# A change to a kernel

A Trainium2 kernel in raw Bass. Each change is traced through the code before it is run; then its result is given, and at the end why.

## The inputs

From the reference program:

~~~python
D_MODEL = 1024
BATCH = 1
SEQ = 512
DEPTH = 2
N_MIXERS = 2
N_NSA_LAYERS = (DEPTH + N_MIXERS - 1) // N_MIXERS
N_DIFF_LAYERS = DEPTH // N_MIXERS
REL_BUCKETS = 32
REL_MAX_DIST = 128
N_BIAS_MAPS = 16
NSA_HEADS = 16
NSA_GROUPS = 4
NSA_HPG = NSA_HEADS // NSA_GROUPS
NSA_HEAD_DIM = D_MODEL // NSA_HEADS
NSA_WIDTH = NSA_HEADS * NSA_HEAD_DIM
NSA_KV = NSA_GROUPS * NSA_HEAD_DIM
CMP_BLOCK = 32
CMP_STRIDE = 16
CMP_HIDDEN = 2 * NSA_HEAD_DIM
SEL_BLOCK = 64
SEL_TOPK = 8
WINDOW = 512
NSA_QBLOCK = 64
NSA_SPLIT_SIZES = [NSA_WIDTH] + [NSA_KV] * 6 + [3 * NSA_HEADS, NSA_WIDTH]
NSA_IN = sum(NSA_SPLIT_SIZES)
DIFF_HEADS = 8
DIFF_HALF = D_MODEL // (2 * DIFF_HEADS)
DIFF_VDIM = 2 * DIFF_HALF
DIFF_WIDTH = DIFF_HEADS * DIFF_VDIM
DIFF_IN = 4 * DIFF_WIDTH
DIFF_QBLOCK = 128
NEG = -1e30
BIG = 1e9
EPS = 1e-6
GRID_W = 64
NA_WIN_ROWS = 8
NA_WIN_COLS = 16
NA_HEADS = 16
NA_HEAD_DIM = D_MODEL // NA_HEADS
MLA_HEADS = 16
MLA_Q_RANK = 384
MLA_KV_RANK = 256
MLA_NOPE = 64
def setup_inputs(seed=0):
    out = dict(first_inputs(seed))
    for name, value in second_inputs(seed + 1).items():
        if name != "x":
            out[name + "_2"] = value
    return out
def setup_inputs(seed=0):
    import zlib
    import numpy as np
    out = dict(_drawn_inputs(seed))
    spreads = {}
    factors = {'diff_lambda_k1': 3.055,
     'diff_lambda_k2': 2.743,
     'norm_g_2': 6.584,
     'na_rpb_2': 8.0,
     'mla_q_norm_2': 8.0,
     'mla_kv_norm_2': 8.0,
     'ple_norm_2': 115.894}
    for name, (base, spread) in spreads.items():
        noise = np.random.default_rng([zlib.crc32(name.encode()), seed]).standard_normal(out[name].shape)
        drawn = base * np.exp(spread * noise) if base else spread * noise
        out[name] = __import__('jax').numpy.asarray(drawn.astype(out[name].dtype))
    for name, factor in factors.items():
        out[name] = (out[name] * factor).astype(out[name].dtype)
    return out
~~~

## The kernel

This version passes the check below. Parts that the changes do not touch are left out, as marked.

~~~python
from contextlib import ExitStack
import numpy as np
import concourse.bass as bass
from concourse import mybir
F32 = mybir.dt.float32
F32R = mybir.dt.float32r
ALU = mybir.AluOpType
ACT = mybir.ActivationFunctionType
AX = mybir.AxisListType.X
P = 128
D = 1024
T = 512
NT = T // P
KC = D // P
UNIT = 2048
EPS = 1e-6
BIG = 3.0e38
MASKED = -1e30
BUCKETS = 32
HEADS = 16
DIFF_HEADS = 8
LAMBDA_INIT = 0.8 - 0.6 * float(np.exp(-0.3))
SPAN = 1024
# ... lines 24 to 27 left out
Q_RANK, KV_RANK = 384, 256
ROPE = 32
PLE = 256
GATES = 3 * HEADS
RUNS = {}
N_UNITS = 0
# ... lines 34 to 40 stand in the diff
                      taken=sum(4 * r["parts"] for r in RUNS.values() if r["taker"] == taker),
                      others=sum(4 * r["parts"] for r in RUNS.values() if r["taker"] != taker))
    N_UNITS += blocks * len(nks)
# ... lines 44 to 51 stand in the diff
_run("diff_v", 2, (4, 4), 512, "tokens")
_run("diff_z", 2, (4, 4), 512, "features")
_run("diff_q", 2, (4, 4), 512, "features")
_run("diff_k", 2, (4, 4), 512, "features")
_run("diff_out", 2, (4, 4), 512, "tokens")
_run("na_v", 2, (4, 4), 512, "tokens")
_run("na_z", 2, (4, 4), 512, "features")
_run("na_q", 2, (4, 4), 512, "features")
_run("na_k", 2, (4, 4), 512, "features")
_run("na_out", 2, (4, 4), 512, "tokens")
_run("ple0_proj", 1, (2,), 1024, "tokens", parts=2)
_run("ple0_gate", 2, (4, 4), 512, "tokens")
# ... lines 64 to 74 left out
def _program(nc, A, out):
    with ExitStack() as ctx:
        def sb(name, cols, dt=F32):
            return ctx.enter_context(nc.sbuf_tensor(name, [P, cols], dt))
        def sem(name):
            return ctx.enter_context(nc.semaphore(name))
# ... lines 81 to 95 left out
        gate = sb("gate", NT * 48)
        subln = sb("subln", DIFF_HEADS)
        SLOTS = 3
        SLOT, BEFORE, NTH = list(range(SLOTS)), [None] * SLOTS, [0] * SLOTS
# ... lines 100 to 108 left out
        w_hi = [ring("w_hi", b, 0, UNIT, F32R) for b in range(SLOTS)]
        w_lo = [ring("w_lo", b, 1, UNIT, F32R) for b in range(SLOTS)]
# ... lines 111 to 120 left out
        split = nc.alloc_sbuf_tensor_at("split", [P, 6 * KC * T], F32R, offset=ARENA_AT)
        x_scratch = nc.dram_tensor("x_scratch", (T, D), F32, kind="Internal").ap()
        psum = ctx.enter_context(nc.psum_tensor("psum", [P, 8, 512], F32))
        def bank(n, width=512):
            return psum[:, n, 0:width]
# ... lines 126 to 130 left out
        w_high, w_ready = sem("w_high"), sem("w_ready")
        w_used = sem("w_used")
        bank_done = sem("bank_done")
        bank_free = {"act": sem("bank_free_act"), "dve": sem("bank_free_dve")}
# ... lines 135 to 144 left out
        split_hi = sem("split_hi")
        x_spilled, x_back = sem("x_spilled"), sem("x_back")
        block = ctx.enter_context(nc.Block())
        LAG = 3
        QH, QL, KH, KL, VH, VL = (n * KC * T for n in range(6))
        class Flow:
            def __init__(self, name, steps, branches, last=None):
# ... lines 152 to 155 left out
                self.scored, self.taken, self.exp = sem(f"{name}_scored"), sem(f"{name}_taken"), sem(f"{name}_exp")
# ... lines 157 to 230 left out
        def _(sp):
            def unit(n):
                sp.dma_start(w_raw[SLOT[n]][:], A["weights"][n]).then_inc(w_loaded[SLOT[n]], 16)
            for t in range(NT):
                sp.dma_start(x[:, t * D:(t + 1) * D], A["x"][t * P:(t + 1) * P]).then_inc(x_in[t], 16)
# ... lines 236 to 239 left out
            for n in range(SLOTS, N_UNITS):
                used, count = consumed(BEFORE[n])
                sp.wait_ge(used, count)
                for f in (nsa_flow, diff_flow, na_flow, mla_flow):
                    if n == RUNS[f.name + "_out"]["unit"] + 2:
                        sp.wait_ge(f.turned, f.steps * (1 if f is diff_flow else 2))
# ... lines 246 to 248 left out
            for t in range(NT):
                sp.wait_ge(chain_normed, final_chain.n + t + 1)
                sp.dma_start(out[t * P:(t + 1) * P, :], at(final_chain.xn + t * D, D)).then_inc(out_written, 16)
# ... lines 252 to 254 left out
        def split_high(act, n, part=0, parts=1):
            b = SLOT[n]
            act.wait_ge(w_loaded[b], 16 * (NTH[n] + 1))
            c = piece(part, parts)
            high = nc.scalar.activation(w_hi[b][:, c], w_raw[b][:, c], ACT.Copy)
            if part + 1 == parts:
                high.then_inc(w_high, 1)
        def split_low(pool, n, part=None, parts=4):
# ... lines 263 to 265 left out
            low = nc.gpsimd.tensor_tensor(w_lo[b][:, c], w_raw[b][:, c], w_hi[b][:, c].bitcast(F32), ALU.subtract)
            if part in (None, parts - 1):
                low.then_inc(w_ready, 1)
        def next_unit(run, i, a):
            return run["unit"] + len(run["nks"]) * (i if run["parts"] == run["blocks"] else 0) + a + 2
        def wait_bank(pe, run, i, j):
            other = "dve" if run["taker"] == "act" else "act"
            pe.wait_ge(bank_free[run["taker"]], run["taken"] + 4 * i + j + 1)
            pe.wait_ge(bank_free[other], run["others"] + j + 1)
# ... lines 275 to 277 left out
        def products(pe, run, i, a, j, banks=4, gated_by=None, between=None, base=0):
            w, nk, u = run["width"], run["nks"][a], len(run["nks"])
            wide = run["parts"] > run["blocks"]
            k0, first = run["k0"] + sum(run["nks"][:a]), 512 * i if wide else 0
            b = SLOT[run["unit"] + a + (0 if wide else u * i)]
            for k in range(nk):
                if between is not None and k == nk // 2:
                    between()
                if gated_by is not None and j == 0:
                    pe.wait_ge(gated_by.gated, gated_by.groups_until(k0 + k))
                for wl, ul in ((0, 1), (1, 0), (0, 0)):
# ... lines 289 to 291 left out
                    if gated_by is not None:
                        uu, at_u = split, at_u + (QL if ul else QH)
                    if wide:
                        uu, at_u = split, WIDE_FROM[run["name"]][ul] + k * T
                    c = k * w + first
                    if run["mode"] == "features":
                        rows = min(w, P)
                        lhs, rhs = ww[:, c + j * P:c + j * P + rows], uu[:, at_u:at_u + T]
                        dst = psum[0:rows, base + j, :]
                    else:
                        lhs, rhs = uu[:, at_u + j * P:at_u + (j + 1) * P], ww[:, c:c + min(w, 512)]
                        dst = bank(j, min(w, 512))
# ... lines 304 to 310 stand in the diff
                for a in range(1 if begun else 0, u):
# ... lines 312 to 320 stand in the diff
                        mm.then_inc(w_used, 1)
        def begin_last(pe, f):
            run = RUNS[f.last]
            pe.wait_ge(w_ready, run["unit"] + 3)
            for j in range(NT):
                mm = products(pe, run, 1, 0, j, base=4)
            mm.then_inc(w_used, 1)
        def last_keys(pe, f, j):
            run = RUNS[f.last]
            pe.wait_ge(w_ready, run["unit"] + 4)
            products(pe, run, 1, 1, j, base=4).then_inc(bank_done, 1)
        def last_taken(f, j):
            return 4 + RUNS[f.last]["taken"] + 4 + j + 1
        def last_keys_high(act, f, j):
            act.wait_ge(bank_done, 4 * (RUNS[f.last]["block"] + 1) + j + 1)
            at_ = KH + (4 + j) * T
            nc.scalar.activation(split[:, at_:at_ + T], bank(4 + j), ACT.Copy).then_inc(split_hi, 1)
        def last_keys_low(dve, f, nth, j):
            dve.wait_ge(split_hi, 4 * (nth + 1) + j + 1)
            hi_, lo_ = KH + (4 + j) * T, KL + (4 + j) * T
            nc.vector.tensor_tensor(split[:, lo_:lo_ + T], bank(4 + j), split[:, hi_:hi_ + T].bitcast(F32), ALU.subtract)\
                .then_inc(bank_free["dve"], 1)
        def project_pool(pool, name, ends=False):
            run = RUNS[name]
            for i in range(run["blocks"]):
# ... lines 346 to 352 stand in the diff
                for a in range(len(run["nks"])):
                    if a + 1 == len(run["nks"]) and take:
                        for j in range(banks):
                            act.wait_ge(bank_done, 4 * (run["block"] + i) + (j + 1 if banks == 4 else 4))
                            if halves:
# ... lines 358 to 364 stand in the diff
            split_next(act, name, 1, 0)
            for j in range(NT):
                if j == 2:
                    compress_turn_scalar(act)
                    split_next(act, name, 1, 1)
                act.wait_ge(bank_done, 4 * (run["block"] + 1) + j + 1)
                take(1, j).then_inc(bank_free["act"], 1)
        def project_vector(dve, name, take, banks=4, halves=False, only=None):
            run = RUNS[name]
            for i in only or range(run["parts"]):
                for j in range(banks):
                    dve.wait_ge(bank_done, 4 * (run["block"] + i) + (j + 1 if banks == 4 else 4))
                    take(i, j).then_inc(bank_free["dve"], 4 // banks if banks != 2 else 1 + 2 * j)
# ... lines 378 to 385 left out
        def split_features_act(high, scale=1.0):
            def take(i, j):
                at_ = high + j * T + i * 4 * T
                return nc.scalar.activation(split[:, at_:at_ + T], bank(j), ACT.Copy, scale=scale)
            return take
        def split_features_dve(name, nth, high, low, scale=1.0):
            def take(i, j):
                nc.vector.wait_ge(split_hi, 4 * (nth + i) + j + 1)
                hi_, lo_ = high + j * T + i * 4 * T, low + j * T + i * 4 * T
                return nc.vector.scalar_tensor_tensor(out=split[:, lo_:lo_ + T], in0=bank(j), scalar=scale,
                                                      in1=split[:, hi_:hi_ + T].bitcast(F32), op0=ALU.mult, op1=ALU.subtract)
            return take
# ... lines 398 to 402 left out
        def split_tokens_dve(nth, high, low):
            def take(i, j):
                nc.vector.wait_ge(split_hi, 4 * (nth + i) + j + 1)
# ... lines 406 to 421 left out
        def split_heads_dve(nth, place):
            def take(i, j):
                nc.vector.wait_ge(split_hi, 4 * (nth + i) + j + 1)
# ... lines 425 to 434 left out
        def near_query_dve(nth):
            def take(i, j):
                nc.vector.wait_ge(split_hi, 4 * (nth + i) + j + 1)
# ... lines 438 to 459 left out
        def load_gain(act, k):
            act.dma_start(gain[k % 2][:], bass.AP(A["gains"].tensor, k * D, [[0, P], [1, D]])).then_inc(gain_in[k % 2], 16)
# ... lines 462 to 483 left out
        def project_turning(pe, c, name, order):
            run = RUNS[name]
            for a, j, turning in order:
                pe.wait_ge(w_ready, run["unit"] + a + 1)
# ... lines 488 to 490 left out
                mm = products(pe, run, 0, a, j, between=None if turning is None else lambda: turn_tile(pe, c, turning))
                if a == 0 and j == 3:
                    mm.then_inc(w_used, 1)
                if a == 1:
                    mm.then_inc(bank_done, 1)
        def square_y(act, c, name, i, j):
            act.wait_ge(bank_done, 4 * (RUNS[name]["block"] + i) + j + 1)
            nc.scalar.activation(at(c.xn + j * D + i * 512, 512), bank(j), ACT.Square, scale=1 / 32,
                                 accum_out=stat_col(Y_LATE if i else Y_EARLY, j)).then_inc(chain_y_square, 1)
        def square_x(act, c, t):
            if c is first_chain:
                act.wait_ge(x_in[t], 16)
            elif c in ple_chains:
                act.wait_ge(bank_free["dve"], 4 + RUNS[("na_out", "mla_out")[ple_chains.index(c)]]["taken"] + 4 + t + 1)
            elif c.post is None:
                act.wait_ge(e_used, 8 * (c is final_chain) + 4 + 4 + t + 1)
# ... lines 507 to 515 left out
        def split_next(act, name, i, a):
            split_high(act, next_unit(RUNS[name], i, a))
# ... lines 518 to 570 left out
        def take_y(dve, c, i, j):
            dve.wait_ge(chain_y_square, c.y + 4 * i + j + 1)
            nc.vector.tensor_tensor(at(Y + j * D + i * 512), bank(j), gain[c.post % 2][:, i * 512:(i + 1) * 512], ALU.mult)\
                .then_inc(bank_free["dve"], 1)
        def add_y(dve, c, name, t):
            run = RUNS[name]
            dve.wait_ge(bank_free["dve"], 4 + run["taken"] + 4 + t + 1)
            dve.wait_ge(chain_y_rstd, c.n - NT + t + 1)
            nc.vector.scalar_tensor_tensor(out=x_tile(t, 0, D), in0=at(Y + t * D, D), scalar=stat_col(Y_RSTD, t),
                                           in1=x_tile(t, 0, D), op0=ALU.mult, op1=ALU.add).then_inc(chain_summed, 1)
# ... lines 581 to 611 left out
        def begin(eng, f):
            run = RUNS[f.name + "_out"]
            eng.wait_ge(bank_free["dve"], 4 + run["taken"] - (4 if f.last else 0))
            eng.wait_ge(bank_free["act"], 4 + run["others"])
        def score_bank(i, m, n):
            return bank(2 * (i % 2) + m, n)
        def exps(act, f, i):
# ... lines 619 to 621 left out
            for m in range(2):
                act.wait_ge(f.taken, 2 * i + m + 1)
                nc.scalar.activation(p_map(f, i, m, n), p_map(f, i, m, n), ACT.Exp, scale=-1.0, bias=stat_of(neg_max, i, m),
                                     accum_out=stat_of(row_sum, i, m)).then_inc(f.exp, 1)
        def first_output(pe, f, j):
            run = RUNS[f.name + "_out"]
            pe.wait_ge(w_ready, run["unit"] + 1)
            pe.wait_ge(f.taken, 2 * (f.steps - 2 + j // 2) + j % 2 + 1)
            mm = products(pe, run, 0, 0, j, gated_by=f)
            if j == 3:
                mm.then_inc(w_used, 1)
        def load_strips(act, f, u):
            if u >= 2:
                act.wait_ge(f.taken, 2 * 4 * f.branches * (u - 1))
# ... lines 636 to 655 left out
        def diff_tensor(pe, f):
            def scores(i):
                u, _, qt, _ = f.list[i]
                n = keys(f, i)
                if i >= 2:
                    pe.wait_ge(f.taken, 2 * i - 2)
                for nth, (a, b) in enumerate(((QL, KH), (QH, KL), (QH, KH))):
                    for m in range(2):
                        lhs = split[64 * m:64 * m + 64, a + u * T + qt * P:a + u * T + qt * P + P]
                        rhs = split[64 * m:64 * m + 64, b + u * T:b + u * T + n]
                        mm = nc.tensor.matmul(score_bank(i, m, n), lhs, rhs, start=(nth == 0), stop=(nth == 2))
                        if nth == 2:
                            mm.then_inc(f.scored, 1)
            def turn(i):
                n = keys(f, i)
                pe.wait_ge(f.p, i + 1)
                if i < 2:
                    pe.wait_ge(bank_free["dve"], last_taken(f, i))
# ... lines 674 to 678 left out
            def values(d):
# ... lines 680 to 685 left out
                for r in range(2):
                    kts = f.list[2 * d + r][3]
                    for kt in kts:
                        pt = pt_cols(2 * d + r, 0, 0).start + kt * P
                        v = kt * D + u * P
                        for nth, (buf, a) in enumerate(((u_lo, VH), (u_hi, VL), (u_hi, VH))):
                            mm = nc.tensor.matmul(head_bank(d, r), buf[:, pt:pt + P], split[:, a + v:a + v + P],
# ... lines 693 to 842 left out
        N_PCT, N_VZ, N_CK, N_PC, N_REP, N_OUT = 16384, 18432, 20480, 20608, 20608, 22656
# ... lines 844 to 847 left out
        def sum_place(f, g, rows=slice(0, P)):
            c = T + (g % 2) * 2 * P
            return out_place(f)[rows, c:c + 2 * P]
        def score_products(f, i, m):
            u, qt, n = f.list[i][0], f.list[i][2], keys(f, i)
            rows = slice(64 * m, 64 * m + 64)
# ... lines 854 to 898 left out
        def pair_tensor(pe, f):
            B = f.branches
            def scores(i):
                if f is nsa_flow and i < 2:
                    pe.wait_ge(bank_free["act"], 4 + RUNS["nsa_out"]["others"] - 2 + 2 * i)
                if i >= 2:
                    pe.wait_ge(f.taken, 2 * i - 2)
                products = [score_products(f, i, m) for m in range(2)]
                for nth in range(3):
                    for m in range(2):
                        mm = nc.tensor.matmul(score_place(f, i, m), *products[m][nth], start=(nth == 0),
                                              stop=(nth == 2 and f is not mla_flow))
                        if nth == 2 and f is not mla_flow:
                            mm.then_inc(f.scored, 1)
            def rotary_scores(steps):
# ... lines 914 to 917 left out
                for nth in range(3):
                    for i, m, pairs in products:
                        mm = nc.tensor.matmul(score_place(f, i, m), *pairs[nth], start=False, stop=(nth == 2))
                        if nth == 2:
                            mm.then_inc(f.scored, 1)
            def turn(i):
# ... lines 924 to 926 left out
                for m in range(2):
# ... lines 928 to 930 left out
                    elif f.last:
                        pe.wait_ge(bank_free["dve"], last_taken(f, m))
# ... lines 933 to 935 left out
            def values(d, m):
# ... lines 937 to 941 left out
                if f.last and m == 0 and g < 2:
                    pe.wait_ge(bank_free["dve"], last_taken(f, 2 + g))
# ... lines 944 to 947 left out
                for kt in order:
                    a, b = (tiles.index(kt) if kt in tiles else None for tiles in (few, more))
                    dst = o.rearrange("p (r c) -> p r c", r=2) if kt in shared else o[:, P:2 * P] if a is None else o[:, 0:P]
                    for nth, buf in enumerate((u_lo, u_hi)):
                        mm = nc.tensor.matmul(dst, value_place(f, d, m, kt), pt_pair(buf, d, m, a, b),
# ... lines 953 to 955 left out
                if f is nsa_flow and br == 0:
                    j, kv = u % 4, 2 * (u // 4) + m
                    for place in (N_PC, N_PCT):
                        c = place + kv * T + 2 * h * P
                        mm = nc.tensor.matmul(o, split[:, N_VZ + (kv * 4 + j) * P:N_VZ + (kv * 4 + j + 1) * P],
                                              split[:, c:c + 2 * P], start=False, stop=False, skip_group_check=True)
                mm.then_inc(f.pv, 1)
# ... lines 963 to 986 left out
        def pair_vector(dve, f):
            B = f.branches
            def score(i):
# ... lines 990 to 994 left out
                for m in range(2):
                    dve.wait_ge(f.scored, 2 * i + m + 1)
                    nc.vector.tensor_tensor_reduce(
                        out=p_map(f, i, m, n), in0=score_bank(i, m, n), in1=bias_of(f, i, m), scale=-1.0,
                        scalar=BIG, op0=ALU.add, op1=ALU.min, accum_out=stat_of(neg_max, i, m)).then_inc(f.taken, 1)
# ... lines 1000 to 1034 left out
        def pair_scalar(act, f):
# ... lines 1036 to 1043 left out
            def low_out(g):
# ... lines 1045 to 1047 left out
                nc.scalar.activation(out_place(f)[64:P, 0:T], psum[64:P, 6 + g % 2, :], ACT.Copy).then_inc(f.low_out, 1)
# ... lines 1049 to 1127 left out
        def load_compress(act):
            act.dma_start(at(N_CONST, 256), A["compress"]).then_inc(cmp_in, 16)
# ... lines 1130 to 1163 left out
        def setup_vector(dve):
            dve.sem_inc(bank_free["dve"], 4)
            dve.sem_inc(bank_free["act"], 4)
            dve.sem_inc(e_used, 4)
# ... lines 1168 to 1177 left out
            done("dve", nc.vector.tensor_tensor(neg_lam[:, 0:1], neg_lam[:, 3:4], neg_lam[:, 2:3], ALU.subtract))
            settle("dve", dve)
            done("dve", nc.vector.tensor_scalar(neg_lam[:, 0:1], neg_lam[:, 0:1], -LAMBDA_INIT, None, ALU.add))
        cmp_sum, cmp_in = sem("cmp_sum"), sem("cmp_in")
        cmp_x, cmp_hi, cmp_lo = sem("cmp_x"), sem("cmp_hi"), sem("cmp_lo")
        cmp_kv, cmp_kv_taken, cmp_s = sem("cmp_kv"), sem("cmp_kv_taken"), sem("cmp_s")
# ... lines 1184 to 1191 stand in the diff
        def hidden_of(side):
            return at(N_HID + side * PART, PART)
        def compress_blocks_vector(dve):
            dve.wait_ge(cmp_in, 32)
            dve.wait_ge(bank_free["dve"], 4 + RUNS["nsa_k"]["taken"] + 4)
# ... lines 1197 to 1203 left out
            act.wait_ge(cmp_x, 4)
            for q in range(4):
                nc.scalar.activation(x_part(q, 0), x_quarter(q), ACT.Copy).then_inc(cmp_hi, 1)
        def compress_low_vector(dve):
            for q in range(4):
# ... lines 1209 to 1236 stand in the diff
            for side in range(2):
                ins = nc.vector.tensor_tensor(hidden_of(side), bank(4 + side, PART), hidden_of(side), ALU.add)
            ins.then_inc(cmp_sum, 1)
        def compress_hidden_scalar(act):
            act.wait_ge(cmp_sum, 1)
            nc.scalar.activation(at(N_HID, 2 * PART), at(N_HID, 2 * PART), ACT.Silu).then_inc(cmp_x, 1)
        def compress_repeat_vector(dve):
            dve.wait_ge(cmp_x, 5)
            for g in range(4):
                q = 2 * (g % 2) + g // 2
                dst = at(N_REP + g * P, P).rearrange("p (j c) -> p j c", j=4)[:, :, 0:CMP]
                src = at(N_HID + PART + q * CMP, CMP).unsqueeze(1).to_broadcast([P, 4, CMP])
                nc.vector.tensor_copy(dst, src).then_inc(cmp_ck, 1)
        def compress_heads_tensor(pe):
            n = 4 * CMP
            pe.wait_ge(cmp_x, 5)
            nc.tensor.matmul(bank(6, n), w2_k, hidden_of(0), start=True, stop=True).then_inc(cmp_kv, 1)
            pe.wait_ge(cmp_ck, 4)
            for g in range(4):
                mm = nc.tensor.matmul(psum[:, 7, g * 64:(g + 1) * 64], at(N_REP + g * P, P), w2_v, start=True, stop=True)
            mm.then_inc(cmp_kv, 1)
# ... lines 1258 to 1273 left out
        def value_bank(j):
            return psum[32 * j:32 * j + 32, 7, 0:256].rearrange("p (k c) -> p k c", k=4)
# ... lines 1276 to 1281 left out
            for j in range(4):
                nc.vector.tensor_tensor(value_part(j, 1), value_bank(j), value_part(j, 0).bitcast(F32), ALU.subtract)\
                    .then_inc(cmp_kv_taken, 1)
        gates_done, gates_turned = sem("gates_done"), sem("gates_turned")
        def gates_of(eng_rows=GATES):
# ... lines 1287 to 1300 stand in the diff
            tr.then_inc(gates_turned, 1)
# ... lines 1302 to 1308 stand in the diff
                        rows = slice(64 * half, 64 * half + 64)
                        a, c = q + (4 * gp + j) * T + qt * P, N_CK + 64 * low + 32 * gp
                        o = (j * NT + qt) * 32
                        mm = nc.tensor.matmul(psum[:, 4 + 2 * gp + half, o:o + 32], split[rows, a:a + P],
                                              split[rows, c:c + 32], start=(nth == 0), stop=(nth == 2))
                        if j == 3 and qt == NT - 1 and nth == 2:
                            mm.then_inc(cmp_s, 1)
# ... lines 1316 to 1321 left out
        def compress_softmax_vector(dve):
# ... lines 1323 to 1343 left out
            dve.wait_ge(bank_free["act"], 4 + RUNS["nsa_gate"]["taken"] + 4)
# ... lines 1345 to 1369 left out
        def ple_tensor(pe, c, nth):
# ... lines 1371 to 1373 left out
            for i in range(2):
                pe.wait_ge(w_ready, run["unit"] + 1)
                for j in range(NT):
                    wait_bank(pe, run, i, j)
                    products(pe, run, i, 0, j).then_inc(bank_done, 1)
# ... lines 1379 to 1382 left out
        def residual_scalar(act, c, nth):
            name, proj = ("na_out", "mla_out")[nth], RUNS[f"ple{nth}_proj"]
# ... lines 1385 to 1389 left out
            def take_p(i, j):
                act.wait_ge(bank_done, 4 * (proj["block"] + i) + j + 1)
                nc.scalar.activation(at(PP + j * D + i * 512), bank(j), ACT.Copy).then_inc(bank_free["act"], 1)
# ... lines 1393 to 1409 left out
        def residual_vector(dve, c, nth):
            name = ("na_out", "mla_out")[nth]
            run = RUNS[name]
            def add_late(j):
                dve.wait_ge(bank_done, 4 * (run["block"] + 1) + j + 1)
                add_residual(1, j).then_inc(bank_free["dve"], 1)
# ... lines 1416 to 1449 left out
        def gate_scalar(act, c, nth):
            name = f"ple{nth}_gate"
            run = RUNS[name]
            def take(i, j):
                act.wait_ge(bank_done, 4 * (run["block"] + i) + j + 1)
                act.wait_ge(e_used, 8 * nth + 4 * i + j + 1)
                nc.scalar.activation(at(SIG + j * 512), bank(j), ACT.Sigmoid).then_inc(bank_free["act"], 1)
# ... lines 1457 to 1484 left out
        def gate_vector(dve, c, nth):
            run = RUNS[f"ple{nth}_gate"]
            def take(i, j):
                dve.wait_ge(bank_free["act"], 4 + run["taken"] + 4 * i + j + 1)
                nc.vector.tensor_tensor(at(SIG + j * 512), at(SIG + j * 512), at(PP + j * D + i * 512), ALU.mult).then_inc(e_mul, 1)
# ... lines 1490 to 1535 left out
        MLA_SCALE = (64 + ROPE) ** -0.5
# ... lines 1537 to 1543 left out
        def latent_squares(act):
            run = RUNS["mla_ckv"]
            for t in range(NT):
                act.wait_ge(bank_free["dve"], 4 + run["taken"] + t + 1)
# ... lines 1548 to 1593 left out
        def mla_rope_vector(dve):
# ... lines 1595 to 1601 left out
            dve.wait_ge(bank_free["dve"], 4 + run["taken"] + 4)
# ... lines 1603 to 1610 left out
        def mla_q_scalar(act):
            run = RUNS["mla_q"]
            for i in range(2):
                for j in range(NT):
                    act.wait_ge(bank_done, 4 * (run["block"] + i) + j + 1)
                    at_ = QH + j * T + i * 4 * T
                    nc.scalar.activation(split[:, at_:at_ + T], bank(j), ACT.Copy, scale=MLA_SCALE).then_inc(split_hi, 1)
# ... lines 1618 to 1622 left out
        def mla_q_vector(dve):
            halves = split_features_dve("mla_q", 20, QH, QL, MLA_SCALE)
# ... lines 1625 to 1629 left out
            for i in range(4):
                for j in range(NT):
                    dve.wait_ge(bank_done, 4 * (run["block"] + i) + j + 1)
                    if i < 2:
                        halves(i, j).then_inc(bank_free["dve"], 1)
                    elif i == 2:
                        nc.vector.scalar_tensor_tensor(out=rope_sum(j), in0=bank(j), scalar=MLA_SCALE, in1=COS,
                                                       op0=ALU.mult, op1=ALU.mult).then_inc(bank_free["dve"], 1)
                    else:
                        if j:
                            dve.wait_ge(rope_high, 2 + j)
                        nc.vector.scalar_tensor_tensor(out=at(ROPE_TMP), in0=bank(j), scalar=MLA_SCALE, in1=SIN,
                                                       op0=ALU.mult, op1=ALU.mult).then_inc(bank_free["dve"], 1)
                        dve.wait_ge(bank_free["dve"], 4 + run["taken"] + 4 * i + j + 1)
                        nc.vector.tensor_tensor(rope_sum(j), rope_sum(j), at(ROPE_TMP), ALU.add).then_inc(rope_high, 1)
                        if j:
                            low_rope(j - 1)
            low_rope(3)
        @block.tensor
        def _(pe):
            setup_tensor(pe)
            turn_tile(pe, first_chain, 0)
# ... lines 1652 to 1662 stand in the diff
            project_tensor(pe, "nsa_out", gated_by=nsa_flow, only=(0,), begun=True)
            project_tensor(pe, "nsa_out", gated_by=nsa_flow, only=(1,),
                           between={(1, 1, 3): lambda: turn_tile(pe, diff_chain, 0)})
            project_turning(pe, diff_chain, "diff_v", INTERLEAVED)
            project_tensor(pe, "diff_v", only=(1,))
            for name in ("diff_z", "diff_q"):
                project_tensor(pe, name)
            project_tensor(pe, "diff_k", only=(0,))
# ... lines 1671 to 1673 left out
            project_tensor(pe, "diff_out", gated_by=diff_flow, only=(0,), begun=True)
# ... lines 1675 to 1684 left out
            project_tensor(pe, "na_out", gated_by=na_flow, only=(1,),
                           between={(1, 1, 3): lambda: turn_tile(pe, ple_chains[0], 0)})
# ... lines 1687 to 1699 left out
            project_tensor(pe, "mla_out", gated_by=mla_flow, only=(1,),
                           between={(1, 1, 3): lambda: turn_tile(pe, ple_chains[1], 0)})
            ple_tensor(pe, ple_chains[1], 1)
            gate_tensor(pe, ple_chains[1], "ple1_gate", None)
        @block.scalar
        def _(act):
            setup_scalar(act)
            first_scalar(act)
            load_gain(act, 1)
            load_compress(act)
            setup_rows_scalar(act)
            project_scalar(act, "nsa_v", split_heads_act(by_group), halves=True)
# ... lines 1712 to 1725 stand in the diff
            project_scalar(act, "nsa_z", silu_x, only=(0,))
            compress_softmax_scalar(act)
            last_z_scalar(act, "nsa_z", silu_x)
            pair_scalar(act, nsa_flow)
            act.wait_ge(nsa_flow.taken, 2 * nsa_flow.steps)
            load_gain(act, 2)
            act.wait_ge(nsa_flow.gated, 2 * KC)
            for t in range(NT):
                act.dma_start(x[:, t * D:(t + 1) * D], A["x"][t * P:(t + 1) * P]).then_inc(x_back, 16)
            chain_scalar(act, diff_chain, "nsa_out")
            for r in range(8):
                rows = slice(r % 2 * 64, r % 2 * 64 + 64)
# ... lines 1738 to 1749 left out
            act.wait_ge(diff_flow.taken, 2 * diff_flow.steps)
# ... lines 1751 to 1753 left out
            for t in range(NT):
                act.dma_start(x[:, t * D:(t + 1) * D], x_scratch[t * P:(t + 1) * P]).then_inc(x_back, 16)
# ... lines 1756 to 1769 left out
            act.wait_ge(na_flow.taken, 2 * na_flow.steps)
# ... lines 1771 to 1773 left out
            for t in range(NT):
                act.dma_start(x[:, t * D:(t + 1) * D], x_scratch[t * P:(t + 1) * P]).then_inc(x_back, 16)
# ... lines 1776 to 1779 left out
            for t in range(NT):
                act.dma_start(x_scratch[t * P:(t + 1) * P], x[:, t * D:(t + 1) * D]).then_inc(x_spilled, 16)
# ... lines 1782 to 1789 left out
            for j in range(NT):
                latent_high(act, j)
                act.wait_ge(bank_done, 4 * (RUNS["mla_z"]["block"] + 1) + j + 1)
                silu_x(1, j).then_inc(bank_free["act"], 1)
            split_next(act, "mla_z", 1, 1)
            project_scalar(act, "mla_k", split_features_act(KH), halves=True)
            project_scalar(act, "mla_v", split_heads_act(by_head), halves=True)
# ... lines 1797 to 1801 left out
            for t in range(NT):
                act.dma_start(x[:, t * D:(t + 1) * D], x_scratch[t * P:(t + 1) * P]).then_inc(x_back, 16)
            load_p(act, 1)
            residual_scalar(act, ple_chains[1], 1)
            gate_scalar(act, final_chain, 1)
# ... lines 1807 to 1813 stand in the diff
            for name in ("diff_v", "diff_z", "diff_q"):
                project_pool(pool, name)
            project_pool(pool, "diff_k", ends=True)
            diff_pool(pool, diff_flow)
            chain_pool(pool, na_chain, "diff_out")
# ... lines 1819 to 1833 left out
        @block.vector
        def _(dve):
# ... lines 1836 to 1838 left out
            project_vector(dve, "nsa_v", split_heads_dve(0, by_group), halves=True)
            project_vector(dve, "nsa_k", to_features(N_KC), only=(0,))
            compress_blocks_vector(dve)
            compress_low_vector(dve)
            def low_keys(i, j):
                dve.wait_ge(split_hi, 4 + j + 1)
# ... lines 1845 to 1855 stand in the diff
            project_vector(dve, "diff_v", split_tokens_dve(4, VH, VL), halves=True)
            project_vector(dve, "diff_q", split_features_dve("q", 6, QH, QL, 0.125), halves=True)
            project_vector(dve, "diff_k", split_features_dve("k", 8, KH, KL), halves=True, only=(0,))
            diff_vector(dve, diff_flow)
            chain_vector(dve, na_chain, "diff_out", 2 * 16 * NT)
            project_vector(dve, "na_v", split_heads_dve(10, by_head), halves=True)
            project_vector(dve, "na_q", near_query_dve(12), halves=True)
            project_vector(dve, "na_k", split_features_dve("k", 14, KH, KL), halves=True, only=(0,))
# ... lines 1864 to 1884 left out
def _bias_rows(table):
# ... lines 1886 to 1891 left out
    rows = np.full((HEADS, SPAN), MASKED, np.float32)
# ... lines 1893 to 1912 left out
def _units(w, run):
    units = []
    for i in range(run["blocks"]):
        k = 0
        for nk in run["nks"]:
            part = w[k * P:(k + nk) * P, i * run["width"]:(i + 1) * run["width"]]
            u = np.zeros((P, UNIT), w.dtype)
            u[:, :nk * run["width"]] = part.reshape(nk, P, run["width"]).transpose(1, 0, 2).reshape(P, -1)
            units.append(u)
            k += nk
    return units
def _layout(inputs):
    f = {k: np.asarray(v) for k, v in inputs.items()}
    w = f["nsa_w_in"][0]
# ... lines 1927 to 1933 stand in the diff
        mats[f"diff_{name}"] = f["diff_w_in"][0][:, n * D:(n + 1) * D]
        mats[f"na_{name}"] = f["na_w_in_2"][0][:, n * D:(n + 1) * D]
    mats["diff_out"], mats["na_out"], mats["mla_out"] = f["diff_w_out"][0], f["na_w_out_2"][0], f["mla_w_out_2"][0]
    w = f["mla_w_in_2"][0]
    mats["mla_cq"], mats["mla_ckv"] = w[:, :Q_RANK], w[:, Q_RANK:Q_RANK + KV_RANK]
    r = w[:, Q_RANK + KV_RANK:Q_RANK + KV_RANK + ROPE]
    swapped = np.concatenate([r[:, 16:], r[:, :16]], 1)
    mats["mla_rope"] = np.concatenate([r] * 4 + [swapped] * 4, 1)
    mats["mla_z"] = w[:, Q_RANK + KV_RANK + ROPE:]
    q = f["mla_w_qb_2"][0].reshape(Q_RANK, HEADS, 96)
    stacked = np.array([4 * r + o for r in range(4) for o in (0, 2, 1, 3)])
    mats["mla_q"] = np.concatenate([
        q[:, :, :64].reshape(Q_RANK, D), q[:, stacked, 64:96].reshape(Q_RANK, 512),
        np.concatenate([q[:, stacked, 80:96], q[:, stacked, 64:80]], 2).reshape(Q_RANK, 512)], 1)
    k = f["mla_w_kvb_2"][0].reshape(KV_RANK, HEADS, P)
    mats["mla_k"], mats["mla_v"] = k[:, :, :64].reshape(KV_RANK, D), k[:, :, 64:].reshape(KV_RANK, D)
    for i in range(2):
# ... lines 1951 to 1960 stand in the diff
    latent[:Q_RANK], latent[Q_RANK:Q_RANK + KV_RANK] = f["mla_q_norm_2"][0], f["mla_kv_norm_2"][0]
    gains = [f["norm_pre"][0], f["norm_post"][0], f["norm_pre"][1], f["norm_post"][1], f["norm_g_2"][0],
             f["ple_norm_2"][0], f["norm_g_2"][1], latent, f["ple_norm_2"][1], f["final_norm_2"]]
    twice = lambda a: np.concatenate([a, a], 0)
    data = dict(
        x=f["x"][0], weights=np.stack(units), gains=np.stack(gains),
        subln=f["diff_subln"][0].reshape(DIFF_HEADS, P).T,
        compress=np.concatenate([twice(f["nsa_cmp_w2_k"][0].T).T, f["nsa_cmp_w2_v"][0],
                                 np.concatenate([f["nsa_cmp_pe_k"][0].T, f["nsa_cmp_pe_v"][0].T], 0), np.zeros((P, 32), w1.dtype)], 1),
        lambdas=np.concatenate([f[f"diff_lambda_{n}"] for n in ("q1", "k1", "q2", "k2")], 1),
# ... lines 1971 to 1984 left out
~~~

## The check

Each version is built for the chip and then run in the instruction-level simulator with its race detector on. The run must end, and the outputs must be finite and agree with the reference within bounds. A version can fail by a data race, a semaphore race, a deadlock, NaN or inf, wrong values, a read of memory that it has not written, or a refusal by the build. The simulator fills memory that was never written with NaN and refuses most reads of bytes that still belong to an earlier tile. The race detector takes semaphore waits and drains, with what follows from them, as order. Queue order serves between TensorE's matmuls and transposes, except in the row-tile case below; on another engine it does not order a compute instruction's write after an earlier compute instruction's read, whatever the distance. It also counts as data races, when nothing orders them, two engines on one PSUM bank and 32-partition quadrant, reads included; two matmuls from different row tiles of one tiling mode into one bank and quadrant; and two Pool instructions in which different Q7 cores both read or both write the same 16 partitions, the cores being counted from each operand's start partition. A wait on an engine's compute instruction covers its earlier compute instructions. Most reads of SBUF or PSUM bytes last written under another tensor's name are refused, padding included.

## Change 1, to the kernel above

~~~diff
--- before.py
+++ after.py
@@ -34,7 +34,7 @@
 N_BLOCKS = 0
 def _run(name, blocks, nks, width, mode, k0=0, parts=None):
     global N_UNITS, N_BLOCKS
-    taker = "act" if name.endswith(("_z", "gate", "cmp", "proj")) else "dve"
+    taker = "act" if name.endswith(("_z", "gate", "cmp0", "cmp1", "proj")) else "dve"
     parts = parts or blocks
     RUNS[name] = dict(name=name, blocks=blocks, nks=nks, width=width, mode=mode, k0=k0, parts=parts,
                       unit=N_UNITS, block=N_BLOCKS, taker=taker,
@@ -44,8 +44,10 @@
     N_BLOCKS += parts
 _run("nsa_v", 1, (4, 4), 512, "tokens")
 _run("nsa_k", 2, (4, 4), 512, "features")
-_run("nsa_cmp", 1, (16, 16), 128, "compress")
-_run("nsa_q", 2, (4, 4), 512, "features")
+_run("nsa_cmp0", 1, (16,), 128, "compress")
+_run("nsa_q0", 1, (4, 4), 512, "features")
+_run("nsa_cmp1", 1, (16,), 128, "compress")
+_run("nsa_q1", 1, (4, 4), 512, "features")
 _run("nsa_gate", 1, (8,), GATES, "features")
 _run("nsa_z", 2, (4, 4), 512, "features")
 _run("nsa_out", 2, (4, 4), 512, "tokens")
@@ -304,7 +306,7 @@
                     mm = nc.tensor.matmul(dst, lhs, rhs, start=(a == 0 and k == 0 and (wl, ul) == (0, 1)),
                                           stop=(a + 1 == u and k + 1 == nk and (wl, ul) == (0, 0)))
             return mm
-        def project_tensor(pe, name, banks=4, gated_by=None, only=None, between=None, begun=False):
+        def project_tensor(pe, name, banks=4, gated_by=None, only=None, between=None, begun=False, base=0):
             run = RUNS[name]
             u = len(run["nks"])
             for i in only or range(run["parts"]):
@@ -312,9 +314,9 @@
                     pe.wait_ge(w_ready, run["unit"] + (0 if run["parts"] > run["blocks"] else u * i) + a + 1)
                     for j in range(banks):
                         if a == 0:
-                            wait_bank(pe, run, i, j if banks == 4 else 3)
+                            wait_bank(pe, run, i, j)
                         mm = products(pe, run, i, a, j, banks, gated_by,
-                                      between.get((i, a, j)) if between else None)
+                                      between.get((i, a, j)) if between else None, base=base)
                         if a + 1 == u:
                             mm.then_inc(bank_done, 4 // banks)
                     if a + 1 < u:
@@ -346,7 +348,7 @@
                 for a in range(len(run["nks"])):
                     if not (ends and i == run["blocks"] - 1 and a == len(run["nks"]) - 1):
                         split_low(pool, next_unit(run, i, a))
-        def project_scalar(act, name, take=None, banks=4, halves=False, only=None):
+        def project_scalar(act, name, take=None, banks=4, halves=False, only=None, split_at=None):
             run = RUNS[name]
             wide = run["parts"] > run["blocks"]
             for i in only or range(run["parts"]):
@@ -358,7 +360,9 @@
                                 take(i, j).then_inc(split_hi, 1)
                             else:
                                 take(i, j).then_inc(bank_free["act"], 4 // banks)
-                    if not (wide and i == 0):
+                            if j == split_at:
+                                split_high(act, next_unit(run, i, a))
+                    if not (wide and i == 0) and (a == 0 or split_at is None):
                         split_high(act, next_unit(run, i, a))
         def last_z_scalar(act, name, take):
             run = RUNS[name]
@@ -1184,8 +1188,9 @@
         cmp_shifted, cmp_exp = sem("cmp_shifted"), sem("cmp_exp")
         cmp_ck, cmp_pct, cmp_pct_high, cmp_pct_taken = sem("cmp_ck"), sem("cmp_pct"), sem("cmp_pct_high"), sem("cmp_pct_taken")
         XQ, PART = 32 * 4 * CMP // 4, 4 * CMP
+        X_PLACE = (QH, QL, QH + 4 * T, QL + 4 * T)
         def x_part(q, low):
-            u = split[:, 8 * q * 2 * PART:8 * (q + 1) * 2 * PART]
+            u = split[:, X_PLACE[q]:X_PLACE[q] + 8 * 2 * PART]
             return u.rearrange("p (o b c) -> p o b c", o=8, b=2)[:, :, low, :]
         def x_quarter(q):
             return at(N_X + q * XQ, XQ).rearrange("p (o c) -> p o c", o=8)
@@ -1209,28 +1214,27 @@
                 dve.wait_ge(cmp_hi, q + 1)
                 nc.vector.tensor_tensor(x_part(q, 1), x_quarter(q), x_part(q, 0).bitcast(F32), ALU.subtract)\
                     .then_inc(cmp_lo, 1)
-        def compress_hidden_tensor(pe):
-            run = RUNS["nsa_cmp"]
+        def compress_hidden_tensor(pe, a):
+            run = RUNS[f"nsa_cmp{a}"]
             pe.wait_ge(cmp_lo, 4)
-            for a in range(2):
-                b = SLOT[run["unit"] + a]
-                pe.wait_ge(w_ready, run["unit"] + a + 1)
-                for o in range(16):
-                    for w in (w_lo, w_hi):
-                        for side in range(2):
-                            rows = slice(64 * side, 64 * side + 64)
-                            c = (16 * a + o) * 2 * PART
-                            mm = nc.tensor.matmul(
-                                bank(4 + side, 2 * PART), w[b][rows, o * P:(o + 1) * P], split[rows, c:c + 2 * PART],
-                                start=(a == 0 and o == 0 and w is w_lo), stop=(a == 1 and o == 15 and w is w_hi))
-                mm.then_inc(*((w_used, 1) if a == 0 else (bank_done, 4)))
+            b = SLOT[run["unit"]]
+            pe.wait_ge(w_ready, run["unit"] + 1)
+            for o in range(16):
+                for w in (w_lo, w_hi):
+                    for side in range(2):
+                        rows = slice(64 * side, 64 * side + 64)
+                        c = X_PLACE[(16 * a + o) // 8] + o % 8 * 2 * PART
+                        mm = nc.tensor.matmul(
+                            bank(4 + side, 2 * PART), w[b][rows, o * P:(o + 1) * P], split[rows, c:c + 2 * PART],
+                            start=(a == 0 and o == 0 and w is w_lo), stop=(a == 1 and o == 15 and w is w_hi))
+            mm.then_inc(bank_done, 4)
             pe.sem_inc(bank_free["act"], 4)
         def compress_hidden_vector(dve):
             dve.wait_ge(cmp_lo, 4)
             nc.vector.memset(at(N_REP, 4 * P), 0.0)
             nc.vector.memset(split[:, N_VZ:N_VZ + HEADS * P].bitcast(F32), 0.0)
             done("dve", nc.vector.memset(split[:, N_CK:N_CK + 128].bitcast(F32), 0.0))
-            dve.wait_ge(bank_done, 4 * RUNS["nsa_cmp"]["block"] + 4)
+            dve.wait_ge(bank_done, 4 * RUNS["nsa_cmp1"]["block"] + 4)
             for side in range(2):
                 done("dve", nc.vector.tensor_copy(hidden_of(side), bank(4 + side)[:, PART:2 * PART]))
             settle("dve", dve)
@@ -1287,14 +1291,15 @@
             return at(N_KC, T, 0, eng_rows)
         def gates_scalar(act):
             run = RUNS["nsa_gate"]
+            act.sem_inc(bank_free["act"], 3)
             act.wait_ge(bank_done, 4 * run["block"] + 4)
-            nc.scalar.activation(gates_of(), psum[0:GATES, 0, :], ACT.Sigmoid).then_inc(gates_done, 1)
-            act.wait_ge(gates_done, 1)
-            act.sem_inc(bank_free["act"], 3)
+            nc.scalar.activation(gates_of(), psum[0:GATES, 4, :], ACT.Sigmoid).then_inc(gates_done, 1)
+        def gates_turned_scalar(act):
             act.wait_ge(gates_turned, 1)
             nc.scalar.activation(gate[:], bank(3, NT * GATES), ACT.Copy).then_inc(bank_free["act"], 1)
         def gates_tensor(pe):
             pe.wait_ge(gates_done, 1)
+            pe.wait_ge(bank_free["dve"], RUNS["nsa_gate"]["others"] + 4)
             for t in range(NT):
                 tr = nc.tensor.transpose(bank(3, NT * GATES)[:, t * GATES:(t + 1) * GATES], gates_of()[:, t * P:(t + 1) * P],
                                          ident[0:GATES, 0:GATES])
@@ -1302,7 +1307,8 @@
         def compress_scores_tensor(pe, gp, j):
             if (gp, j) == (0, 0):
                 pe.wait_ge(cmp_kv_taken, 6)
-                pe.wait_ge(bank_free["dve"], 4 + RUNS["nsa_q"]["taken"] + 8)
+                pe.wait_ge(bank_free["dve"], 4 + RUNS["nsa_q1"]["taken"] + 4)
+                pe.wait_ge(gates_done, 1)
             for qt in range(NT):
                 for nth, (q, low) in enumerate(((QL, 0), (QH, 1), (QH, 0))):
                     for half in range(2):
@@ -1652,11 +1658,11 @@
             turn_tile(pe, first_chain, 1)
             project_turning(pe, first_chain, "nsa_v", HALF_BY_HALF)
             project_tensor(pe, "nsa_k")
-            compress_hidden_tensor(pe)
-            project_tensor(pe, "nsa_q", only=(0,))
-            compress_heads_tensor(pe)
-            project_tensor(pe, "nsa_q", only=(1,))
-            project_tensor(pe, "nsa_gate", banks=1)
+            compress_hidden_tensor(pe, 0)
+            project_tensor(pe, "nsa_q0")
+            compress_hidden_tensor(pe, 1)
+            project_tensor(pe, "nsa_q1", between={(0, 0, 2): lambda: compress_heads_tensor(pe)})
+            project_tensor(pe, "nsa_gate", banks=1, base=4)
             project_tensor(pe, "nsa_z", only=(0,), between={(0, a, j): beside_first_z(pe, a, j) for a in range(2) for j in range(NT)})
             project_tensor(pe, "nsa_z", only=(1,), between={(1, 1, 2): lambda: compress_turn_tensor(pe)})
             pair_tensor(pe, nsa_flow)
@@ -1712,14 +1718,22 @@
             project_scalar(act, "nsa_k", only=(0,))
             compress_blocks_scalar(act)
             project_scalar(act, "nsa_k", lambda i, j: nc.scalar.activation(split[:, KH + j * T:KH + (j + 1) * T], bank(j), ACT.Copy),
-                           halves=True, only=(1,))
-            project_scalar(act, "nsa_cmp")
+                           halves=True, only=(1,), split_at=0)
+            project_scalar(act, "nsa_cmp0")
+            project_scalar(act, "nsa_q0", split_features_act(QH, 0.125), halves=True, split_at=1)
             compress_hidden_scalar(act)
-            project_scalar(act, "nsa_q", split_features_act(QH, 0.125), halves=True, only=(0,))
+            project_scalar(act, "nsa_cmp1")
+            split_next(act, "nsa_q1", 0, 0)
             compress_heads_scalar(act)
-            project_scalar(act, "nsa_q", split_features_act(QH, 0.125), halves=True, only=(1,))
+            take_q1 = split_features_act(QH + 4 * T, 0.125)
+            for j in range(NT):
+                act.wait_ge(bank_done, 4 * RUNS["nsa_q1"]["block"] + j + 1)
+                take_q1(0, j).then_inc(split_hi, 1)
+                if j == 1:
+                    split_next(act, "nsa_q1", 0, 1)
             gates_scalar(act)
             project_scalar(act, "nsa_gate")
+            gates_turned_scalar(act)
             act.wait_ge(chain_normed, first_chain.n + NT)
             load_strips(act, nsa_flow, 0)
             load_strips(act, nsa_flow, 1)
@@ -1807,7 +1821,7 @@
         @block.gpsimd
         def _(pool):
             first_pool(pool)
-            for name in ("nsa_v", "nsa_k", "nsa_cmp", "nsa_q", "nsa_gate", "nsa_z"):
+            for name in ("nsa_v", "nsa_k", "nsa_cmp0", "nsa_q0", "nsa_cmp1", "nsa_q1", "nsa_gate", "nsa_z"):
                 project_pool(pool, name)
             pair_pool(pool, nsa_flow)
             chain_pool(pool, diff_chain, "nsa_out")
@@ -1845,11 +1859,11 @@
                 return nc.vector.tensor_tensor(split[:, KH + 4 * T + j * T:KH + 5 * T + j * T], bank(j),
                                                split[:, KH + j * T:KH + (j + 1) * T].bitcast(F32), ALU.subtract)
             project_vector(dve, "nsa_k", low_keys, only=(1,))
+            project_vector(dve, "nsa_q0", split_features_dve("q", 2, QH, QL, 0.125))
             compress_hidden_vector(dve)
-            project_vector(dve, "nsa_q", split_features_dve("q", 2, QH, QL, 0.125), only=(0,))
             compress_repeat_vector(dve)
             compress_heads_vector(dve)
-            project_vector(dve, "nsa_q", split_features_dve("q", 2, QH, QL, 0.125), only=(1,))
+            project_vector(dve, "nsa_q1", split_features_dve("q", 3, QH + 4 * T, QL + 4 * T, 0.125))
             compress_softmax_vector(dve)
             pair_vector(dve, nsa_flow)
             chain_vector(dve, diff_chain, "nsa_out", 16 * NT)
@@ -1927,7 +1941,7 @@
     kv = [w[:, D + 256 * n:D + 256 * (n + 1)] for n in range(6)]
     slots = np.array([(2 * gp + half) * 4 + j for gp in range(2) for j in range(4) for half in range(2)])
     cols = (slots[:, None] * 64 + np.arange(64)).reshape(-1)
-    mats = {"nsa_q": w[:, :D][:, cols], "nsa_k": np.concatenate([m[:, 64 * g:64 * g + 64] for g in range(4) for m in kv[:2]] + [kv[2], kv[4]], 1),
+    mats = {"nsa_q0": w[:, :D][:, cols[:512]], "nsa_q1": w[:, :D][:, cols[512:]], "nsa_k": np.concatenate([m[:, 64 * g:64 * g + 64] for g in range(4) for m in kv[:2]] + [kv[2], kv[4]], 1),
             "nsa_v": np.concatenate([kv[3], kv[5]], 1), "nsa_gate": w[:, 2560:2608], "nsa_z": w[:, 2608:][:, cols],
             "nsa_out": f["nsa_w_out"][0][cols]}
     for n, name in enumerate(("q", "k", "v", "z")):
@@ -1951,10 +1965,10 @@
         mats[f"ple{i}_gate"], mats[f"ple{i}_proj"] = f["ple_w_gate_2"][i], f["ple_w_proj_2"][i]
     units = []
     for name, run in RUNS.items():
-        if name == "nsa_cmp":
+        if name in ("nsa_cmp0", "nsa_cmp1"):
             w1 = [f[n][0].reshape(32, 64, P).transpose(1, 0, 2).reshape(64, 32 * P) for n in ("nsa_cmp_w1_k", "nsa_cmp_w1_v")]
             w1 = np.concatenate(w1, 0)
-            units += [w1[:, :UNIT], w1[:, UNIT:]]
+            units.append(w1[:, :UNIT] if name == "nsa_cmp0" else w1[:, UNIT:])
         else:
             units += _units(mats[name], run)
     latent = np.zeros(D, np.float32)
~~~

### Trace

1. The diff, in order.
- `_run`: the taker "act" now matches "cmp0" and "cmp1".
- Runs: `nsa_cmp`→`nsa_cmp0`, `nsa_cmp1`; `nsa_q`→`nsa_q0`, `nsa_q1`, interleaved. Units, blocks and bank counts shift.
- `project_tensor`: adds `base`, and `wait_bank` takes plain j.
- `project_scalar`: `split_at` moves one weight split inside the take loop.
- `X_PLACE`/`x_part`: move quarters of the split x inside `split`.
- `compress_hidden_tensor(pe, a)`: one half per call, banks 4 and 5, `bank_done` +4 and `bank_free["act"]` +4 each.
- `compress_hidden_vector`: waits for cmp1's block.
- Gates: PSUM bank 4, early `sem_inc` 3, separate `gates_turned_scalar`, and a new `bank_free["dve"]` wait in `gates_tensor`.
- `compress_scores_tensor`: a wait on q1 and on `gates_done`.
- Tensor, scalar, pool and vector programs are reordered; `_layout` splits the q matrix and the w1 units.

2. Numbering. Units: v 0-1, k 2-5, cmp0 6, q0 7-8, cmp1 9, q1 10-11, gate 12, z 13-16. Blocks: v 0, k 1-2, cmp0 3, q0 4, cmp1 5, q1 6, gate 7, z 8-9. The unit total is unchanged. Each layout piece is in run order: `w1[:, :UNIT]`, `cols[:512]`, `w1[:, UNIT:]`, `cols[512:]`. The same 512-column blocks result.

3. Does splitting follow unit order on both engines? Pool via `next_unit`: k gives 4,5,6,7; cmp0 8; q0 9,10; cmp1 11; q1 12,13; gate 14. ACT: k block 0 gives 4,5; k block 1 gives 6 at a=0 and 7 after j=0; cmp0 8; q0 9, then 10 after j=1; cmp1 11; `split_next(act, "nsa_q1", 0, 0)` 12; then 13 after j=1; gate 14. The orders are identical. With `a == 0 or split_at is None` no unit is split twice.

4. Can a split wait on a slot not freed yet? With three slots, 7 needs 4 used (a=0 of k block 1, finished before j=0's `bank_done`); 9 needs cmp0; 10 needs 7; 12 needs cmp1, already implied by `cmp_sum`; 13 needs 10, finished before a=1 products. The body of `consumed` and the slot tables are left out. The one-unit gate run already ends in `bank_done` with no `w_used`, the same form cmp0 and cmp1 now have.

5. `X_PLACE` overlap. `KC*T` is 4096, so QH=0, QL=4096. With CMP 31 (its definition is left out, but (SEQ - CMP_BLOCK) // CMP_STRIDE + 1 gives it), PART is 124 and a quarter is 8*248=1984 columns, less than 4T. Quarters: 0-1983, 4096-6079, 2048-4031, 6144-8127; disjoint. cmp0 (o 0..15) uses X_PLACE[0], [1]; cmp1 uses [2], [3]. The reader's offset `o % 8 * 2 * PART` matches the writer's rearrange: o=8, a=0 reads 4096, o=15, a=1 reads 6144+1736, ending at 8128.

6. Does q0 overwrite x still needed by cmp1? q0 writes QH+j*T and QL+j*T for j 0..3, which cover quarters 0 and 1. The takes wait for q0's `bank_done`, from matmuls queued after cmp0. TensorE matmuls complete in program order, so cmp0's reads are over. q1 writes QH+4T and QL+4T, after cmp1 likewise. No overlap.

7. Accumulation across q0. Banks 4 and 5 start at a=0, o=0, `w_lo` and stop at a=1, o=15. q0 writes banks 0-3, and the Trainium skill's PSUM page confines a first-matmul clear to its own bank and quadrants. The partial sums survive. The two sides are different row tiles but in different banks.

8. `bank_free` values. DVE: initial 4, v to 8, k to 16, q0 to 20, q1 to 24. ACT: initial 4, cmp0 to 8, cmp1 to 12, early increment to 15, turned copy to 16.
- q0 waits DVE 13+j, ACT 5+j: correct banks of k block 1.
- q1 waits DVE 17+j, ACT 9+j: last value 12, reached by the tensor queue itself.
- gate waits ACT 9, DVE 21.
- z waits ACT 13..16, DVE 21..24.

9. Could the early +3 meet an earlier wait ambiguously? ACT issues it after waiting on q1's j=3 `bank_done`, from a matmul behind both TensorE `sem_inc`s and the q1 waits. So 12→15 is ordered. It admits z to banks 0-2 only, each also gated by DVE 21..23. z's j=3 needs 16, which only `gates_turned_scalar` gives before any z take.

10. Gate in bank 4: is DVE still reading the compress sums there? DVE 21 is q1's j=0 take, behind `compress_hidden_vector` on DVE, and a wait covers earlier instructions. Closed. `psum[0:GATES, 4, :]` matches `psum[0:rows, base + j, :]`. The first scores write bank 4 only after `gates_done`, so ACT's read is complete.

11. Bank 3 for transposes. Now `RUNS["nsa_gate"]["others"] + 4` = 24, q1's j=3 take, which itself waited on `split_hi` from ACT's read of that bank. Both readers are finished. `beside_first_z` is left out; its gates call had to precede z's j=3 before too, because that wait already needed the turned copy.

12. Deadlock search around heads. PE: cmp1, q1 a=0 j=0,1, then half of j=2, then `cmp_x` 5. ACT reaches `compress_hidden_scalar` after q0's takes and needs `cmp_sum`; DVE reaches it after q0's takes and needs `bank_done` 24, cmp1. cmp1 needs unit 9, split before q0's takes. q1 a=0 needs unit 10, split at q0 j=1. `cmp_ck` comes from DVE after `cmp_x`. ACT then splits 11 and 12 and waits in heads, which PE has issued without needing 11. Nothing circles back.

13. `split_hi`: v 4, k 8, q0 9..12 (nth 2), q1 13..16 (nth 3), diff_v still nth 4. DVE's `i=0` with shifted bases gives the former addresses.

14. Memsets of N_VZ, N_CK, N_REP move behind q0 on DVE. They still come after `cmp_lo` 4 and before `cmp_sum`, hence before heads write there. Columns 18432 and above are outside q0's 0-6143. `gates_of()` at N_KC is written after gate's `bank_done`, which follows DVE 21, so the compress-block reads and DVE's heads work are behind it. The act wait on `gates_done` that was dropped is replaced by the PE waits.

15. Later counts: scores need DVE 4+16+4=24; the softmax waits ACT 4+8+4=16, the turned copy. Heads use banks 6 and 7, apart from bank 2's open group. Scores reach banks 6 and 7 only after `cmp_kv_taken` 6.

16. Weighing. No fault is found. The riskiest new access is the gate matmul into bank 4 while q1 is still being taken; DVE 21 from `wait_bank` closes it, and `pe.wait_ge(gates_done, 1)` closes the next write. The remaining doubt lies in left-out lines (slot table, heads, `beside_first_z`). The forecast is a pass.

Verdict before the run: it passes the check (chance of passing: 86 in 100).

### Result

The version passed the check. It also gave the right result on a Trainium2 chip.

## Why change 1 passed

A near version failed with a data race:

~~~text
RaceCondition: Single-core race (core 0)
READ(split_66) without proper synchronization with prior op WRITE(split_66) which is DVE instruction #42, but this READ is only synchronized with DVE instructions through #41.
Prior Instruction I-13649 : DVE TensorScalarPtr wait:S[split_hi]>=9 out=[dt.float32r@split_66_set+4096:[[24576, 128], [1, 512]]] in=[dt.float32@psum_set:[[4096, 128], [1, 512]], 0.125, dt.float32@split_66_set:[[24576, 128], [1, 512]]] op0=AluOpType.mult reverse0=False op1=AluOpType.subtract reverse1=False apply_transpose=False is_tensor_scalar_addr=False is_scalar_tensor_tensor=True is_tensor_tensor_scan=False negate_second_output=False  update:S[bank_free_dve]++1
[cut]
~~~

From that version to this one:

~~~diff
--- before.py
+++ after.py
@@ -1189,6 +1189,7 @@
         cmp_ck, cmp_pct, cmp_pct_high, cmp_pct_taken = sem("cmp_ck"), sem("cmp_pct"), sem("cmp_pct_high"), sem("cmp_pct_taken")
         XQ, PART = 32 * 4 * CMP // 4, 4 * CMP
+        X_PLACE = (QH, QL, QH + 4 * T, QL + 4 * T)
         def x_part(q, low):
-            u = split[:, 8 * q * 2 * PART:8 * (q + 1) * 2 * PART]
+            u = split[:, X_PLACE[q]:X_PLACE[q] + 8 * 2 * PART]
             return u.rearrange("p (o b c) -> p o b c", o=8, b=2)[:, :, low, :]
         def x_quarter(q):
@@ -1223,5 +1224,5 @@
                     for side in range(2):
                         rows = slice(64 * side, 64 * side + 64)
-                        c = (16 * a + o) * 2 * PART
+                        c = X_PLACE[(16 * a + o) // 8] + o % 8 * 2 * PART
                         mm = nc.tensor.matmul(
                             bank(4 + side, 2 * PART), w[b][rows, o * P:(o + 1) * P], split[rows, c:c + 2 * PART],
~~~

The easiest place to break was the split x under the first query projection. `cmp1` now runs after `nsa_q0`, so the second half of x must survive `nsa_q0`'s takes. ACT writes QH + j*T (columns 0-2047) and DVE writes QL + j*T (4096-6143). `X_PLACE = (QH, QL, QH + 4 * T, QL + 4 * T)` puts quarters 0 and 1, which `cmp0` has already read, inside those ranges. Quarters 2 and 3 lie at 2048-4031 and 6144-8127, which only `nsa_q1` overwrites after `cmp1`.

The near version kept x contiguous. `cmp1` read `c = (16 * a + o) * 2 * PART`, columns 3968-7935 with `PART` at 124. The message names the DVE write at `split_66_set+4096`, 512 wide, waiting for `split_hi` 9. That is `nsa_q0`'s low part at j=0, landing on quarter 2. The cut message does not name the reader; likely it is a `cmp1` matmul, with nothing making it wait for DVE #42. Such an overlap would also destroy the x data that `cmp1` needs, so making `cmp1` wait for that write would still give wrong sums (not run).

The deciding rule is in the message: a read must be synchronized with the prior write. The column ranges come from the code. In this version the old x is read by matmuls queued before `nsa_q0`'s, whose `bank_done` gates the takes; the Trainium skill's TensorE page states that matmuls complete in program order.

The trace in hindsight. The forecast was right. Steps 5 and 6 decided it: four disjoint quarters, `nsa_q0` over quarters 0 and 1 only, and `nsa_q1` over the others after `cmp1`. The near version's message confirms the write at 4096 and the `split_hi` value 9 of step 13. Step 5 inferred `CMP` as 31 from printed sizes. Step 4 rested on the left-out slot tables and `consumed`, step 11 on the left-out `beside_first_z`, and steps 12, 14 and 15 partly on left-out lines of the heads' code. The pass settles those doubts for the simulator, and the chip run gave the right result.

To carry over. When a consumer is moved behind another stage that reuses its buffer, list the column ranges that stage writes and check that each lies only on data whose last reader comes before it.
